# A change to a kernel

A Trainium2 kernel in raw Bass. Each change is traced through the code before it is run; then its result is given, and at the end why.

## The inputs

From the reference program:

~~~python
D_MODEL = 1024
BATCH = 1
SEQ = 512
DEPTH = 2
CHUNK = 64
N_META = 16
N_A_LAYERS = DEPTH // 2
N_B_LAYERS = DEPTH - N_A_LAYERS
S5_GROUP = 16
S5_GROUPS = D_MODEL // S5_GROUP
S5_STATE = 64
S5_MIN_STEP = 1e-3
S5_MAX_STEP = 1e-1
N_HEADS = 16
N_KV_HEADS = 4
HEAD_DIM = 64
GQ = N_HEADS // N_KV_HEADS
WINDOW = 128
WINDOW_CHUNKS = WINDOW // CHUNK
FFN_DIM = 2816
CONV_WIDTH = 3
RMS_EPS = 1e-6
NEG_INF = -1e30
kernel_name = 'yoco_s5_swa_sink_convffn_meta'
_drawn_inputs = setup_inputs
def setup_inputs(seed: int = 0) -> dict:
    key = jax.random.key(seed)
    ks = jax.random.split(key, 24)
    nrm = jax.random.normal
    f32 = jnp.float32
    D, F, G, P, Hc = D_MODEL, FFN_DIM, S5_GROUPS, S5_STATE, S5_GROUP
    qd, kvd = N_HEADS * HEAD_DIM, 2 * N_KV_HEADS * HEAD_DIM
    n_idx = jnp.arange(P, dtype=f32)
    return {
        'x': nrm(ks[0], (BATCH, SEQ, D), f32),
        'meta': nrm(ks[1], (N_META, D), f32),
        's5_norm': 1.0 + 0.02 * nrm(ks[2], (N_A_LAYERS, D), f32),
        's5_lambda_re': -0.5 + 0.01 * nrm(ks[3], (N_A_LAYERS, G, P), f32),
        's5_lambda_im': math.pi * n_idx + 0.01 * nrm(ks[4], (N_A_LAYERS, G, P), f32),
        's5_log_step': jax.random.uniform(ks[5], (N_A_LAYERS, G), f32, math.log(S5_MIN_STEP), math.log(S5_MAX_STEP)),
        's5_b_re': nrm(ks[6], (N_A_LAYERS, G, P, Hc), f32) * (2 * Hc) ** -0.5,
        's5_b_im': nrm(ks[7], (N_A_LAYERS, G, P, Hc), f32) * (2 * Hc) ** -0.5,
        's5_c_re': nrm(ks[8], (N_A_LAYERS, G, Hc, P), f32) * (2 * P) ** -0.5,
        's5_c_im': nrm(ks[9], (N_A_LAYERS, G, Hc, P), f32) * (2 * P) ** -0.5,
        's5_d': nrm(ks[10], (N_A_LAYERS, D), f32),
        's5_w_glu': nrm(ks[11], (N_A_LAYERS, D, 2 * D), f32) * D ** -0.5,
        'kv_norm': 1.0 + 0.02 * nrm(ks[12], (D,), f32),
        'w_kv': nrm(ks[13], (D, kvd), f32) * D ** -0.5,
        'attn_norm': 1.0 + 0.02 * nrm(ks[14], (N_B_LAYERS, D), f32),
        'w_q': nrm(ks[15], (N_B_LAYERS, D, qd), f32) * D ** -0.5,
        'sinks': 0.5 * nrm(ks[16], (N_B_LAYERS, N_HEADS), f32),
        'w_o': nrm(ks[17], (N_B_LAYERS, qd, D), f32) * qd ** -0.5,
        'ffn_norm': 1.0 + 0.02 * nrm(ks[18], (DEPTH, D), f32),
        'ffn_w_up': nrm(ks[19], (DEPTH, D, 2 * F), f32) * D ** -0.5,
        'ffn_conv': nrm(ks[20], (DEPTH, CONV_WIDTH, 2 * F), f32) * CONV_WIDTH ** -0.5,
        'ffn_w_down': nrm(ks[21], (DEPTH, F, D), f32) * F ** -0.5,
        'final_norm': 1.0 + 0.02 * nrm(ks[22], (D,), f32),
    }
def setup_inputs(seed=0):
    import zlib
    import numpy as np
    out = dict(_drawn_inputs(seed))
    spreads = {}
    factors = {'s5_norm': 5.671,
     's5_lambda_re': 8.0,
     's5_b_re': 2.898,
     's5_b_im': 2.92,
     's5_c_re': 2.888,
     's5_c_im': 2.876,
     'kv_norm': 8.0,
     'attn_norm': 8.0,
     'sinks': 4.288,
     'ffn_norm': 2.784,
     'final_norm': 2.825}
    for name, (base, spread) in spreads.items():
        noise = np.random.default_rng([zlib.crc32(name.encode()), seed]).standard_normal(out[name].shape)
        drawn = base * np.exp(spread * noise) if base else spread * noise
        out[name] = __import__('jax').numpy.asarray(drawn.astype(out[name].dtype))
    for name, factor in factors.items():
        out[name] = (out[name] * factor).astype(out[name].dtype)
    return out
~~~

## The kernel

This version passes the check below. Parts that the changes do not touch are left out, as marked.

~~~python
from contextlib import ExitStack
import numpy as np
import concourse.bass as bass
from concourse import mybir
F32 = mybir.dt.float32
F32R = mybir.dt.float32r
I32 = mybir.dt.int32
ACT = mybir.ActivationFunctionType
ALU = mybir.AluOpType
AX = mybir.AxisListType
P = 128
D = 1024
SEQ = 512
META = 16
L = SEQ + META
HALF = L // 2
KD = D // P
FFN = 2816
KF = FFN // P
EPS = 1e-6
G, S, HC = 64, 64, 16
T = 8
NC = L // T
PAIRS = G // 2
POOL_MAPS = 6
V_COL = 512 - 7 * (NC - 1)
SP_ROWS = 5
NV = NC - 1
MID_C = NV // 2
TH = T * HC
CH = 64
# ... lines 32 to 35 left out
HD = 64
HEADS = 16
KVH = 4
HP = HEADS // 2
CONV = 3
LIVE = (META - (CONV - 1)) // 4 * 4
# ... lines 42 to 46 left out
REAL_TOKENS = ((META, MID), (MID, L))
Q_PART = 7
# ... lines 49 to 54 stand in the diff
W_AT = (0, 6, 12, 17)
S_GLU = 0
# ... lines 57 to 59 left out
S_Q = S_KV + 2 * 4
# ... lines 61 to 64 left out
class Chain:
    def __init__(self, eng, sem):
        self.eng, self.sem, self.base, self.moving, self.k = eng, sem, 0, None, 0
    def did(self, ins):
        self.k += 1
        ins.then_inc(self.sem, 1)
        return self.value()
    def value(self):
        v = self.base + self.k
        return v if self.moving is None else self.moving + v
    def wait(self, value):
        self.eng.wait_ge(self.sem, value)
    def sync(self):
        self.eng.wait_ge(self.sem, self.value())
    def link(self, ins):
        self.did(ins)
        self.sync()
# ... lines 82 to 87 left out
def trunk(nc, x, meta, s5_norm, s5_lambda_re, s5_lambda_im, s5_log_step, s5_b_re, s5_b_im, s5_c_re, s5_c_im,
          s5_d, s5_w_glu, kv_norm, w_kv, attn_norm, w_q, sinks, w_o, ffn_norm, ffn_w_up, ffn_conv, ffn_w_down,
          final_norm, out, k_scratch, v_scratch):
    first = (nc.sbuf_base + 31) // 32 * 8
    last = nc.sbuf_usable_end // 4
    def at(name, col, cols, dtype=F32):
        assert first + col + cols <= last, name
        return nc.alloc_sbuf_tensor_at(name, [P, cols], dtype, offset=4 * (first + col))
# ... lines 96 to 98 left out
        def put(self, name, cols, dtype=F32):
# ... lines 100 to 103 left out
    W_RAW, W_SPL = KF * P, 2 * KF * P
    Z_K = 0
    Z_H = Z_K + 632
    Z_RAW = Z_H + KD * L
    Z_SPL = Z_RAW + W_RAW
    Z_A = Z_SPL + W_SPL
    Z_B = Z_A + 2 * KD * L
# ... lines 111 to 113 left out
    ident = z.put("ident", P)
    ones = z.put("ones", P)
    gains = z.put("gains", 7 * KD)
# ... lines 117 to 119 left out
    eps = z.put("eps", 1)
# ... lines 121 to 148 left out
    xc = za.put("xc", T * D)
    x_raw = tiles(at("x_raw", Z_A + KD * L, KD * L), KD)
# ... lines 151 to 153 left out
    u5 = zb.put("u5", G * NC)[:].rearrange("p (g c) -> p g c", g=G)
    cpow = [zb.put(f"cpow{r}", PAIRS * (T + 1) * HC)[:].rearrange("p (q k h) -> p q k h", q=PAIRS, k=T + 1)
            for r in range(2)]
    toep = zb.put("toep", G * TH)[:].rearrange("p (g c) -> p g c", g=G)
    zst = zb.put("zst", 3 * 8 * NC)[:].rearrange("p (u r q c) -> p u r q c", u=3, r=2, q=4)
    Z_ZST = zb.col - 3 * 8 * NC
    ltmp = [at(f"ltmp{n}", Z_ZST + 512 * n, 512) for n in range(2)]
    junk = at("junk", Z_B, 2 * D)
    Z_TOEP = Z_B + G * NC + 2 * PAIRS * (T + 1) * HC
    xn = at("xn", Z_TOEP, G * TH)[:].rearrange("p (g t h) -> p g t h", g=G, t=T)
# ... lines 164 to 167 left out
    after = lambda r: phase[:, :, r, MID_C + 1:NV]
    before = lambda r: phase[:, :, r, 0:MID_C][:, :, ::-1]
# ... lines 170 to 173 left out
    turn8 = zc.put("turn8", PAIRS)
    chunk8 = zc.put("chunk8", MID_C)
    ptmp = zc.put("ptmp", 4 * TH)
    ssq5 = zc.put("ssq5", T)
    rst5 = zc.put("rst5", T)
    dgain = zc.put("dgain", KD)
# ... lines 180 to 184 left out
    pi = zp.put("pm_int", PAIRS, I32)
# ... lines 186 to 189 left out
    lst = zp.put("lst", 2)
    g5row = zp.put("g5row", PAIRS * HC)
# ... lines 192 to 211 stand in the diff
            for r in range(2)]
    bpad = [at(f"bpad{r}", Z_SPL + W_RAW + 1024 * r, PAIRS * 2 * HC)[:].rearrange("p (q g h) -> p q g h", q=PAIRS, g=2)
# ... lines 214 to 254 left out
    with ctx:
        sem = lambda name: ctx.enter_context(nc.semaphore(name))
        slot = [ctx.enter_context(nc.psum_tensor(f"slot{n}", [P, 2, 512], F32)) for n in range(4)]
# ... lines 258 to 262 left out
        raw_landed = [sem(f"raw_landed{b}") for b in range(NB)]
        hi_done, lo_done, slab_used = sem("hi_done"), sem("lo_done"), sem("slab_used")
        act_chain, dve_chain, pool_chain = sem("act_chain"), sem("dve_chain"), sem("pool_chain")
        consts_set, par_in, rows_in, b_in, c_in, g5_in, xt_in = (
# ... lines 267 to 286 stand in the diff
        h_full, glu_x_hi, glu_x_lo = (sem(n) for n in ("h_full", "glu_x_hi", "glu_x_lo"))
        h_copied = [sem(f"h_copied{n}") for n in range(2)]
        glu_sig, glu_mul = sem("glu_sig"), sem("glu_mul")
# ... lines 290 to 312 left out
        PAR = [slot[2][:, 1, n * PAIRS:(n + 1) * PAIRS] for n in range(3)]
# ... lines 314 to 321 stand in the diff
            if name[0] == "y" and name[-1] == "a" and at_bank % 2:
# ... lines 323 to 326 left out
        in_bank = lambda name: slot[2][:, bank_of[name] % 2, :]
# ... lines 328 to 333 left out
        def bank_gone(eng, name):
            n = int(name[1])
            if name[0] == "w":
                eng.wait_ge(win_copied, 2 * n + 1 + "ab".index(name[2]))
            elif name[0] == "g":
# ... lines 339 to 350 stand in the diff
                              gelu_scratch[k].rearrange("(t h) g c -> g h t c", t=T)[g]).then_inc(gy_in[k % 4], 16)
        @block.sync
        def _(sp):
            dma = sp.dma_start
# ... lines 355 to 374 stand in the diff
                    sp.wait_ge(lo_done, split)
                dma(buffer_of(raw_all, buf, nk).rearrange("p (k c) -> p k c", k=nk), src).then_inc(raw_landed[buf], 16)
            def half(w, n, col):
                return w[:, n * KC:(n + 1) * KC, bass.ds(col, P)]
# ... lines 379 to 385 stand in the diff
            def gelu_in(k):
                sp.wait_ge(gy_out[k % 4], 16 * (k // 4 + 1))
# ... lines 388 to 408 stand in the diff
            for n in range(4):
                stream_in(n)
            def two_streams(w, start, turns, other, base):
                with sp.Fori(start, turns) as i:
                    cols = [sp.snap(i * P + c) for c in (0, other)]
                    for n in range(4):
                        split = sp.snap(i * 4 + (base + n - 3))
                        load(n, half(w, n % 2, cols[n // 2]), KC, split)
            def down(w, base):
                with sp.Fori(0, KD) as i:
                    col = sp.snap(i * P)
                    for n in range(4):
                        split = sp.snap(i * 4 + (base + n - 3))
                        load(n, w[:, W_AT[n]:W_AT[n] + DN[n], bass.ds(col, P)], DN[n], split)
            def one_stream(w, tiles, base):
                with sp.Fori(0, tiles // 2) as i:
                    cols = [sp.snap(i * (2 * P) + n * P) for n in range(2)]
# ... lines 426 to 483 left out
        def _(act):
            chain = Chain(act, act_chain)
            run = nc.scalar.activation
            def split(s, buf, landed, nk):
                act.wait_ge(raw_landed[buf], landed)
                act.wait_ge(slab_used, s - (NB - 1))
                run(buffer_of(w_hi_all, buf, nk), buffer_of(raw_all, buf, nk), ACT.Copy).then_inc(hi_done, 1)
            def split_at(base, m, q, nk):
                buf = q % NB
                first = base + q
                if isinstance(m, int):
                    split(first + 4 * m, buf, 4 * (first + 4 * m - buf) + 16, nk)
                else:
# ... lines 497 to 504 stand in the diff
            def kernel_out(b):
# ... lines 506 to 548 stand in the diff
            def input_map(b):
                for r in range(2):
# ... lines 551 to 572 stand in the diff
                run(before(0), after(0), ACT.Copy)
                run(before(1), after(1), ACT.Copy, scale=-1.0)
# ... lines 575 to 628 stand in the diff
                        if n == 2:
                            act.wait_ge(win_pool, 8 - POOL_MAPS)
                            act.wait_ge(win_dve, POOL_MAPS)
                        run(buffer_of(w_hi_all, n, KC), buffer_of(raw_all, n, KC), ACT.Copy).then_inc(hi_done, 1)
# ... lines 633 to 793 left out
        def _(pe):
            mm, tr = nc.tensor.matmul, nc.tensor.transpose
# ... lines 796 to 803 left out
            for t in range(2):
                ins = mm(PAR[2][t * S:(t + 1) * S], lst[0:PAIRS, t:t + 1].to_broadcast([PAIRS, S]),
                         ident[0:PAIRS, 0:PAIRS], start=True, stop=True)
# ... lines 807 to 818 stand in the diff
                    for e in range(KD):
                        ins = mm(slot[1][t * S:(t + 1) * S, r, :].rearrange("p (q d e) -> p e q d", d=2, e=KD)[:, e],
                                 craw[r][:, e, :],
# ... lines 822 to 826 left out
            tr(ROWS[:, 0:7 * KD], grow[0:7 * KD, :], ident[0:7 * KD, 0:7 * KD])
            for n in range(3):
# ... lines 829 to 839 stand in the diff
                ins.then_inc(first_full, 1)
            def input_map(b):
                pe.wait_ge(*((win_dve, b + 1) if b < POOL_MAPS else (win_pool, b + 1 - POOL_MAPS)))
                if b == 0:
                    pe.wait_ge(first_copied, ROWS_COPIED)
                for r in range(2):
                    ps = begin_bank(f"w{b}{'ab'[r]}")
                    for q in range(4):
                        ins = tr(ps[:, q * P:(q + 1) * P], win_t[:, b % 2, r, q].rearrange("p t h -> p (t h)"),
                                 ident[:, :])
                    ins.then_inc(bank_full, 1)
            def additions(b):
                for x in "ab":
                    bank_gone(pe, f"w{b}{x}")
                if b < 2:
                    pe.wait_ge(first_copied, U_COPIED + 7)
                else:
                    pe.wait_ge(z_ready, b - 1)
                for q in range(4):
                    for r in range(2):
                        for t in range(2):
                            col = V_COL + (r * 4 + q) * NV
                            ins = mm(flat(b % 2)[t * S:(t + 1) * S, col:col + NV],
                                     win[b][:, r, q, t * S:(t + 1) * S],
                                     u5[:, 2 * (4 * b + q) + t, 0:NV], start=True, stop=True)
                ins.then_inc(v_full, 1)
            def kernels(b):
                pe.wait_ge(consts_set, 4)
                pe.wait_ge(dsame_ready, b + 1)
# ... lines 869 to 896 stand in the diff
                ps = slot[2 + k % 2]
# ... lines 898 to 904 left out
                tr(ps[:, 0, 0:META], xt_meta[0:META, k * P:(k + 1) * P], ident[0:META, 0:META])
                for n in range(4):
                    col = (META, META + P, 0, P)[n]
# ... lines 908 to 938 stand in the diff
                nk = sum(chunks)
                start, stop = part or (0, nk)
# ... lines 941 to 1163 left out
        def _(dve):
# ... lines 1165 to 1226 left out
            link(tt(lam[1], a["mag"], a["s"], ALU.mult))
            ltmp_of = lambda n: [ltmp[r][:, 0:n * PAIRS].rearrange("p (k q) -> p k q", k=n) for r in range(2)]
# ... lines 1229 to 1234 stand in the diff
            tt(a["cr"], a["n"], a["lr"], ALU.mult)
            tt(a["a"], lam[1], a["li"], ALU.mult)
# ... lines 1237 to 1241 left out
            link(tt(coef[1][:, :], a["ci"], a["d"], ALU.mult))
            dve.wait_ge(consts_set, 3)
# ... lines 1244 to 1256 stand in the diff
            dve.wait_ge(first_full, B_FULL)
            dve.wait_ge(first_full, C_FULL)
            cmul([bbar[r][:, :, :] for r in range(2)], cg, B_RAW,
                 [ltmp[r][:, :].rearrange("p (q h) -> p q h", q=PAIRS) for r in range(2)])
            nc.vector.memset(zst[:, :, :, :, 0:1].rearrange("p u r q c -> p (u r q) c"), 0.0)
            link(nc.vector.memset(rhot[:, :, 0:1], 0.0))
            for r in range(2):
# ... lines 1264 to 1271 stand in the diff
                lp = [own[0][:, r * T * PAIRS:(r + 1) * T * PAIRS].rearrange("p (k q) -> p k q", k=T)
                      [:, T - 1::-1, 4 * b:4 * b + 4].rearrange("p t q -> p q t")[:, :, :, None]
                      .to_broadcast([P, 4, T, HC]) for r in range(2)]
                bb = [bbar[r][:, 4 * b:4 * b + 4, None, :].to_broadcast([P, 4, T, HC]) for r in range(2)]
                tmp = own[1].rearrange("p (q t h) -> p q t h", q=4, t=T)
                o = [win_t[:, b % 2, r] for r in range(2)]
                tt(o[0], lp[0], bb[0], ALU.mult)
                tt(o[1], lp[0], bb[1], ALU.mult)
                link(tt(tmp, lp[1], bb[1], ALU.mult))
                link(tt(o[0], o[0], tmp, ALU.subtract))
# ... lines 1282 to 1290 stand in the diff
                q4 = slice(4 * b, 4 * b + 4)
# ... lines 1292 to 1307 left out
                tt(zst[:, b % 3, :, :, 1:NC], zprod, v, ALU.add).then_inc(z_ready, 1)
            def glu_x_low(k):
                dve.wait_ge(glu_x_hi, k + 1)
# ... lines 1311 to 1322 stand in the diff
                glu_x_low(k)
            for k in (1, 3, 5, 7):
                stream(k)
            def update(p, m, e, g, last_slab):
                dve.wait_ge(slab_used, last_slab)
                first, product = {"dn0": (0, acc_of), "o": (LIVE, live_of), "dn1": (META, real_of)}[p]
# ... lines 1329 to 1492 left out
        def _(pool):
            chain = Chain(pool, pool_chain)
            link = chain.link
            tt, ts, memset = nc.gpsimd.tensor_tensor, nc.gpsimd.tensor_scalar, nc.gpsimd.memset
# ... lines 1497 to 1502 left out
            nc.gpsimd.tensor_copy(pick[0:2, :].rearrange("p (t s) -> p t s", t=2),
                                  ident[0:2, 0:2, None].to_broadcast([2, 2, S])).then_inc(consts_set, 1)
            link(nc.gpsimd.iota(chunk_int[:, :], pattern=[[T, MID_C]], base=T, channel_multiplier=0))
            nc.gpsimd.tensor_copy(chunk8[:, :], chunk_int[:, :]).then_inc(consts_set, 1)
# ... lines 1507 to 1518 stand in the diff
                q4 = slice(4 * b, 4 * b + 4)
                c0 = [cpow[r][:, q4, 0, None, :].to_broadcast([P, 4, T, HC]) for r in range(2)]
                lp = [lpow[r][:, 1:T + 1, q4].rearrange("p k q -> p q k")[:, :, :, None].to_broadcast([P, 4, T, HC])
                      for r in range(2)]
                o = [cpow[r][:, q4, 1:T + 1, :] for r in range(2)]
                tmp = ptmp[:, :].rearrange("p (q k h) -> p q k h", q=4, k=T)
                tt(o[0], c0[0], lp[0], ALU.mult)
                link(tt(tmp, c0[1], lp[1], ALU.mult))
                tt(o[1], c0[1], lp[0], ALU.mult)
                link(tt(o[0], o[0], tmp, ALU.add))
                link(tt(tmp, c0[0], lp[1], ALU.mult))
                tt(o[1], o[1], tmp, ALU.subtract).then_inc(cpow_ready, 1)
                pool.wait_ge(cpow_ready, b + 1)
            def input_maps(b):
# ... lines 1533 to 1541 left out
                link(tt(o[0], o[0], tmp, ALU.subtract))
# ... lines 1543 to 1559 stand in the diff
                tt(buffer_of(w_lo_all, buf, nk), buffer_of(raw_all, buf, nk), f32(buffer_of(w_hi_all, buf, nk)),
                   ALU.subtract).then_inc(lo_done, 1)
# ... lines 1562 to 1699 left out
~~~

## The check

Each version is built for the chip and then run in the instruction-level simulator with its race detector on. The run must end, and the outputs must be finite and agree with the reference within bounds. A version can fail by a data race, a semaphore race, a deadlock, NaN or inf, wrong values, a read of memory that it has not written, or a refusal by the build. The simulator fills memory that was never written with NaN and refuses most reads of bytes that still belong to an earlier tile.

## Change 1, to the kernel above

~~~diff
--- before.py
+++ after.py
@@ -49,6 +49,7 @@
 GRP = 3
 FAR = 1e30
 MAGIC = 1.5 * 2.0 ** 23
+TURN = 6.283185
 NB = 4
 KC = KD // 2
 DN = (6, 6, 5, 5)
@@ -192,20 +193,20 @@
     pick = zp.put("pick", P)
     zh = Zone(Z_H, KD * L)
     rhot = zh.put("rhot", PAIRS * NV)[:].rearrange("p (q c) -> p q c", q=PAIRS)
-    Z_GY = Z_H + 4 * L
-    win_t = at("win_t", Z_GY, 2 * 2 * 4 * TH)[:].rearrange("p (b r q t h) -> p b r q t h", b=2, r=2, q=4, t=T)
-    gy = at("gy", Z_GY, 4 * L)[:].rearrange("p (b n x c) -> p b n x c", b=4, n=4, x=2)
+    win_t = at("win_t", Z_H + 4 * L, 2 * 2 * 4 * TH)[:].rearrange("p (b r q t h) -> p b r q t h", b=2, r=2, q=4, t=T)
+    gy = x_raw.rearrange("p k (n x c) -> p k n x c", n=4, x=2)
     zh = Zone(Z_H, KD * L)
     brow = [zh.put(f"brow{r}", P * HC)[:].rearrange("p (s h) -> p s h", h=HC) for r in range(2)]
     grow = at("grow", Z_SPL + W_RAW + 2048, P)
     crow = at("crow", Z_SPL + W_RAW + 2048 + P, 3 * P)
     sinkrow = at("sinkrow", Z_SPL + W_RAW + 2048 + 4 * P, HEADS)
     pads = lambda zone: [zone + (W_AT[n] + KC) * P for n in range(2)]
-    same = at("same", pads(Z_RAW)[0], TH)
-    dsame = [at(f"dsame{n}", (pads(Z_RAW)[0] + TH, pads(Z_RAW)[1])[n], P) for n in range(2)]
-    zeros = at("zeros", pads(Z_RAW)[1] + P, TH)
-    kern = [at(f"kern{n}", pads(Z_SPL)[n], TH) for n in range(2)]
-    kern_scratch = nc.dram_tensor("kern_scratch", (8, 8, HC, TH), F32, kind="Internal").ap()
+    kern = [at(f"kern{n}", pads(Z_SPL)[n], 2 * TH - HC) for n in range(2)]
+    same = at("same", pads(Z_SPL)[0] + 2 * TH - HC, HC)
+    dsame = [at(f"dsame{n}", col, P) for n, col in enumerate(
+        [pads(Z_RAW)[n] + a * P for n in range(2) for a in range(2)]
+        + [zone + (W_AT[n] + KC) * P for zone in (Z_RAW, Z_SPL) for n in (2, 3)])]
+    kern_scratch = nc.dram_tensor("kern_scratch", (8, 8, HC, 2 * TH - HC), F32, kind="Internal").ap()
     gelu_scratch = nc.dram_tensor("gelu_scratch", (8, P, 8, NC), F32, kind="Internal").ap()
     craw = [at(f"craw{r}", Z_SPL + W_AT[r] * P, KD * S)[:].rearrange("p (e s) -> p e s", e=KD) for r in range(2)]
     bbar = [at(f"bbar{r}", Z_SPL + W_AT[2 + r] * P, PAIRS * HC)[:].rearrange("p (q h) -> p q h", q=PAIRS)
@@ -267,20 +268,19 @@
             sem(n) for n in ("consts_set", "par_in", "rows_in", "b_in", "c_in", "g5_in", "xt_in"))
         x_in = [sem(f"x_in{n}") for n in range(2)]
         first_full, first_copied = sem("first_full"), sem("first_copied")
-        PAR_FULL, GAIN_FULL, B_FULL, C_FULL, ROWS_FULL, U_FULL = range(1, 7)
+        PAR_FULL, GAIN_FULL, C_FULL, ROWS_FULL, B_FULL, U_FULL = range(1, 7)
         C_COPIED, ROWS_COPIED, U_COPIED = 2, 3, 4
         angles_ready, sincos_ready, lpow_ready, args_ready, turns_ready, ssq5_ready, rst5_ready, xn_ready = (
             sem(n) for n in ("angles_ready", "sincos_ready", "lpow_ready", "args_ready", "turns_ready", "ssq5_ready",
                              "rst5_ready", "xn_ready"))
-        bbar_ready, bpad_zero, bpad_ready, rhot_ready = (
-            sem(n) for n in ("bbar_ready", "bpad_zero", "bpad_ready", "rhot_ready"))
+        bbar_ready, bpad_zero, bpad_ready, rhot_ready, kern_zero = (
+            sem(n) for n in ("bbar_ready", "bpad_zero", "bpad_ready", "rhot_ready", "kern_zero"))
         cpow_ready, win_dve, win_pool, dgain_ready, dsame_ready, kern_ready = (
             sem(n) for n in ("cpow_ready", "win_dve", "win_pool", "dgain_ready", "dsame_ready",
                              "kern_ready"))
         bank_full, v_full, z_ready, gy_ready = (sem(n) for n in ("bank_full", "v_full_s5", "z_ready", "gy_ready"))
         win_copied = sem("win_copied")
-        toep_zero = [sem(f"toep_zero{b}") for b in range(4)]
-        toep_in = [sem(f"toep_in{n}") for n in range(4)]
+        toep_in = [sem(f"toep_in{n}") for n in range(6)]
         kern_out = [sem(f"kern_out{n}") for n in range(2)]
         gy_out = [sem(f"gy_out{n}") for n in range(4)]
         gy_in = [sem(f"gy_in{n}") for n in range(4)]
@@ -314,8 +314,9 @@
         ROWS = slot[2][:, 1, P:512]
         GAIN = slot[2][:, 0, :].rearrange("p (q h) -> p q h", q=PAIRS)
         B_RAW = [slot[3][:, r, :].rearrange("p (h q) -> p q h", q=PAIRS) for r in range(2)]
+        ORDER = "w0 w1 w2 g0 w3 g1 w4 g2 w5 g3 y0 g4 y1 g5 y2 w6 g6 y3 w7 g7 y4 y5 y6 y7"
         banks = []
-        for step in ("w0 w1 g0 w2 g1 w3 g2 w4 g3 w5 w6 w7 y0 y1 g4 y2 g5 y3 g6 y4 g7 y5 y6 y7").split():
+        for step in ORDER.split():
             banks += [step] if step[0] == "g" else [step + "a", step + "b"]
         bank_of, at_bank = {}, 0
         for name in banks:
@@ -339,12 +340,13 @@
                 eng.wait_ge(kern_ready, n + 1)
             else:
                 eng.wait_ge(gy_ready, n + 1)
-        TOEP_IN = [(0, T), (0, T), (1, T), (1, T), (0, 2 * T), (1, 2 * T), (2, T), (3, T)]
+        TOEP_IN = (0, 0, 1, 1, 2, 3, 4, 5)
         def kernel_rows(eng, first, last):
             for t in range(T):
                 src = kern_scratch[first:last].rearrange("b g h c -> h (b g) c")
-                eng.dma_start(toep[t * HC:(t + 1) * HC, 8 * first:8 * last, t * HC:TH],
-                              src[:, :, 0:TH - t * HC]).then_inc(toep_in[TOEP_IN[first][0]], 16)
+                eng.dma_start(toep[t * HC:(t + 1) * HC, 8 * first:8 * last, :],
+                              src[:, :, (T - 1 - t) * HC:(2 * T - 1 - t) * HC]
+                              ).then_inc(toep_in[TOEP_IN[first]], 16)
         def gelu_rows(eng, k, groups):
             for g in groups:
                 eng.dma_start(x_raw[g * HC:(g + 1) * HC, k, :].rearrange("h (t c) -> h t c", t=T),
@@ -355,20 +357,16 @@
             dma(lrow[0:PAIRS, :], s5_lambda_re[0].rearrange("(q t) s -> q (t s)", t=2)).then_inc(par_in, 16)
             dma(irow[0:PAIRS, :], s5_lambda_im[0].rearrange("(q t) s -> q (t s)", t=2)).then_inc(par_in, 16)
             dma(lst[0:PAIRS, :], s5_log_step[0].rearrange("(q t) -> q t", t=2)).then_inc(par_in, 16)
-            dma(g5row[0:2, :].rearrange("p (q h) -> p q h", h=HC), s5_norm[0].rearrange("(q t h) -> t q h", t=2, h=HC)
-                ).then_inc(g5_in, 16)
+            for r, c in enumerate((s5_c_re, s5_c_im)):
+                dma(craw[r].rearrange("p e s -> p (e s)"),
+                    c[0].rearrange("g h s -> (g h) s").rearrange("(p e) s -> p (e s)", e=KD)).then_inc(c_in, 16)
+            dma(xc[0:2, :], meta.rearrange("(c t) d -> c (t d)", t=T)).then_inc(x_in[0], 16)
+            for n in range(2):
+                cols = slice(n * T // 2 * D, (n + 1) * T // 2 * D)
+                dma(xc[2:NC, cols], x[0].rearrange("(c t) d -> c (t d)", t=T)[:, cols]).then_inc(x_in[n], 16)
             for r, b in enumerate((s5_b_re, s5_b_im)):
                 dma(brow[r][0:PAIRS].rearrange("p s h -> p (s h)"), b[0].rearrange("(q t) s h -> q (t s h)", t=2)
                     ).then_inc(b_in, 16)
-            for r, c in enumerate((s5_c_re, s5_c_im)):
-                dma(craw[r].rearrange("p e s -> p (e s)"),
-                    c[0].rearrange("g h s -> (g h) s").rearrange("(p e) s -> p (e s)", e=KD)).then_inc(c_in, 16)
-            for n, g in enumerate((ffn_norm[0], kv_norm, attn_norm[0], ffn_norm[1], final_norm, s5_norm[0], s5_d[0])):
-                dma(grow[n * KD:(n + 1) * KD, :], g.rearrange("(k p) -> k p", p=P)).then_inc(rows_in, 16)
-            dma(crow[0:4 * KF, :].rearrange("q (r p) -> q r p", r=3),
-                ffn_conv.rearrange("l t (m p) -> (l t m) p", p=P).rearrange("(r q) p -> q r p", r=3)
-                ).then_inc(rows_in, 16)
-            dma(sinkrow[:, :], sinks[0].partition_broadcast(P)).then_inc(rows_in, 16)
             def load(buf, src, nk, split):
                 if split is not None:
                     sp.wait_ge(hi_done, split)
@@ -379,7 +377,6 @@
             for n in range(4):
                 load(n, half(glu_v, n % 2, n // 2 * D), KC, None)
             def kernel_in(first, last):
-                sp.wait_ge(toep_zero[first // 2], 16)
                 for b in range(first, last):
                     sp.wait_ge(kern_out[b % 2], 16 * (b // 2 + 1))
                 kernel_rows(sp, first, last)
@@ -388,21 +385,18 @@
                 gelu_rows(sp, k, range(SP_ROWS))
             def stream_in(n):
                 dma(xt[:, n * D:(n + 1) * D], x[0, n * P:(n + 1) * P, :]).then_inc(xt_in, 16)
-            sp.wait_ge(consts_set, 4)
             sp.wait_ge(first_full, U_FULL + 7)
-            for b in range(4):
-                dma(toep[:, 16 * b:16 * (b + 1), :], zeros[:, None, :].to_broadcast([P, 16, TH])).then_inc(toep_zero[b], 16)
             kernel_in(0, 2)
             kernel_in(2, 4)
+            kernel_in(4, 5)
             gelu_in(0)
-            kernel_in(4, 5)
+            kernel_in(5, 6)
             gelu_in(1)
+            kernel_in(6, 7)
             gelu_in(2)
-            kernel_in(5, 6)
+            kernel_in(7, 8)
             gelu_in(3)
-            kernel_in(6, 7)
             gelu_in(4)
-            kernel_in(7, 8)
             for k in (5, 6, 7):
                 gelu_in(k)
             dma(xt_meta[0:META, :], meta).then_inc(xt_in, 16)
@@ -497,8 +491,7 @@
                     split(m * 4 + first, buf, m * 16 + (4 * (first - buf) + 16), nk)
             def gelu_out(k):
                 act.wait_ge(gy_ready, k + 1)
-                act.dma_start(gelu_scratch[k].rearrange("p g c -> p (g c)"), gy[:, k % 4].rearrange("p n x c -> p (n x c)")
-                              ).then_inc(gy_out[k % 4], 16)
+                act.dma_start(gelu_scratch[k].rearrange("p g c -> p (g c)"), x_raw[:, k, :]).then_inc(gy_out[k % 4], 16)
             def gelu_in(k):
                 act.wait_ge(gy_out[k % 4], 16 * (k // 4 + 1))
                 gelu_rows(act, k, range(SP_ROWS, 8))
@@ -506,43 +499,44 @@
                 act.wait_ge(kern_ready, b + 1)
                 act.dma_start(kern_scratch[b].rearrange("g h c -> (g h) c"), kern[b % 2][:, :]
                               ).then_inc(kern_out[b % 2], 16)
-            act.wait_ge(par_in, 48)
-            act.dma_start(xc[0:2, :], meta.rearrange("(c t) d -> c (t d)", t=T)).then_inc(x_in[0], 16)
-            for n in range(2):
-                cols = slice(n * T // 2 * D, (n + 1) * T // 2 * D)
-                act.dma_start(xc[2:NC, cols], x[0].rearrange("(c t) d -> c (t d)", t=T)[:, cols]).then_inc(x_in[n], 16)
+            act.dma_start(g5row[0:2, :].rearrange("p (q h) -> p q h", h=HC),
+                          s5_norm[0].rearrange("(q t h) -> t q h", t=2, h=HC)).then_inc(g5_in, 16)
+            for n, g in enumerate((ffn_norm[0], kv_norm, attn_norm[0], ffn_norm[1], final_norm, s5_norm[0], s5_d[0])):
+                act.dma_start(grow[n * KD:(n + 1) * KD, :], g.rearrange("(k p) -> k p", p=P)).then_inc(rows_in, 16)
+            act.dma_start(crow[0:4 * KF, :].rearrange("q (r p) -> q r p", r=3),
+                          ffn_conv.rearrange("l t (m p) -> (l t m) p", p=P).rearrange("(r q) p -> q r p", r=3)
+                          ).then_inc(rows_in, 16)
+            act.dma_start(sinkrow[:, :], sinks[0].partition_broadcast(P)).then_inc(rows_in, 16)
             act.wait_ge(angles_ready, 1)
             run(pm["s"][:, :], pm["a"][:, :], ACT.Sin)
             chain.link(run(pm["c"][:, :], pm["a"][:, :], ACT.Sin, scale=0.5))
             chain.link(run(pm["c"][:, :], pm["c"][:, :], ACT.Square))
             run(pm["c"][:, :], pm["c"][:, :], ACT.Copy, scale=-2.0, bias=1.0).then_inc(sincos_ready, 1)
-            act.wait_ge(consts_set, 1)
-            for t in range(T):
-                if t == 0:
-                    act.wait_ge(x_in[0], 32)
-                if t == T // 2:
-                    act.wait_ge(x_in[1], 16)
-                    act.wait_ge(first_full, C_FULL)
-                    for r in range(2):
-                        run(cpow[r][:, :, 0, :], slot[1][:, r, :].rearrange("p (q h) -> p q h", q=PAIRS), ACT.Copy,
-                            scale=(1.0, -1.0)[r]).then_inc(first_copied, 1)
-                if t >= 2:
-                    chain.wait(chain.value() - 1)
-                chain.did(run(junk[0:NC, (t % 2) * D:(t % 2 + 1) * D], xc[0:NC, t * D:(t + 1) * D], ACT.Square,
-                              accum_out=ssq5[0:NC, t:t + 1]))
-            chain.sync()
-            run(ssq5[0:NC, :], ssq5[0:NC, :], ACT.Sqrt, scale=1.0 / D, bias=eps[0:NC, :]).then_inc(ssq5_ready, 1)
-            act.wait_ge(rst5_ready, 1)
-            for t in range(T):
-                run(xn[0:NC, :, t, :], xc[0:NC, t * D:(t + 1) * D].rearrange("c (g h) -> c g h", g=G), ACT.Copy,
-                    scale=rst5[0:NC, t:t + 1]).then_inc(xn_ready, 1)
+            act.wait_ge(first_full, C_FULL)
+            for r in range(2):
+                run(cpow[r][:, :, 0, :], slot[1][:, r, :].rearrange("p (q h) -> p q h", q=PAIRS), ACT.Copy,
+                    scale=(1.0, -1.0)[r]).then_inc(first_copied, 1)
             act.wait_ge(first_full, ROWS_FULL)
             run(gains[:, :], ROWS[:, 0:7 * KD], ACT.Copy)
             for half in range(2):
                 part = slice(half * CH, (half + 1) * CH)
                 run(sink[part, :], sinkrow[part, :].rearrange("p (a b) -> p a b", b=2)[:, :, half], ACT.Copy)
             run(conv_w[:, :], ROWS[:, 7 * KD:7 * KD + 12 * KF], ACT.Copy).then_inc(first_copied, 1)
-            for b in range(8):
+            def squares(t):
+                if t == 0:
+                    act.wait_ge(x_in[0], 32)
+                if t == T // 2:
+                    act.wait_ge(x_in[1], 16)
+                if t >= 2:
+                    chain.wait(chain.value() - 1)
+                chain.did(run(junk[0:NC, (t % 2) * D:(t % 2 + 1) * D], xc[0:NC, t * D:(t + 1) * D], ACT.Square,
+                              accum_out=ssq5[0:NC, t:t + 1]))
+            def diagonals():
+                act.wait_ge(consts_set, 1)
+                act.wait_ge(dgain_ready, 1)
+                for b in range(8):
+                    run(dsame[b][:, :], ident[:, :], ACT.Copy, scale=dgain[:, b:b + 1]).then_inc(dsame_ready, 1)
+            def input_copy(b):
                 act.wait_ge(first_full, U_FULL + b)
                 run(u5[:, 8 * b:8 * (b + 1), :].rearrange("p (a g) c -> p a (g c)", a=2),
                     slot[b % 2][:, :, 0:4 * NC], ACT.Copy).then_inc(first_copied, 1)
@@ -551,22 +545,27 @@
                     name = f"w{b}{'ab'[r]}"
                     bank_wait(act, name)
                     run(win[b][:, r].rearrange("p q s -> p (q s)"), in_bank(name), ACT.Copy).then_inc(win_copied, 1)
-            def diagonal(b):
-                act.wait_ge(dgain_ready, 1)
-                run(dsame[b % 2][:, :], ident[:, :], ACT.Copy, scale=dgain[:, b:b + 1]).then_inc(dsame_ready, 1)
             def kernels(b):
-                if b >= 2:
+                if b < 2:
+                    act.wait_ge(kern_zero, b + 1)
+                else:
                     act.wait_ge(kern_out[b % 2], 16 * (b // 2))
                 name = f"g{b}"
                 bank_wait(act, name)
-                run(kern[b % 2][:, :], in_bank(name)[:, 0:TH], ACT.Copy).then_inc(kern_ready, 1)
+                run(kern[b % 2][:, TH - HC:], in_bank(name)[:, 0:TH], ACT.Copy).then_inc(kern_ready, 1)
                 kernel_out(b)
-                if b + 2 < 8:
-                    diagonal(b + 2)
+            def padded_b():
+                act.wait_ge(bpad_zero, 1)
+                act.wait_ge(bbar_ready, 1)
+                for r in range(2):
+                    for g2 in range(2):
+                        part = slice(g2 * S, (g2 + 1) * S)
+                        ins = run(bpad[r][part, :, g2, :], bbar[r][part, :, :], ACT.Copy)
+                ins.then_inc(bpad_ready, 1)
             def turns():
                 act.wait_ge(args_ready, 1)
-                run(after(1), after(2), ACT.Sin)
-                chain.link(run(after(0), after(2), ACT.Sin, scale=0.5))
+                run(after(1), after(2), ACT.Sin, scale=-TURN)
+                chain.link(run(after(0), after(2), ACT.Sin, scale=0.5 * TURN))
                 chain.link(run(after(0), after(0), ACT.Square))
                 chain.link(run(after(0), after(0), ACT.Copy, scale=-2.0, bias=1.0))
             def mirror():
@@ -575,54 +574,65 @@
                 run(before(2), after(1), ACT.Copy)
                 run(after(2), after(1), ACT.Copy, scale=-1.0).then_inc(turns_ready, 1)
             def gelu(k):
-                if k >= 4:
-                    act.wait_ge(gy_out[k % 4], 16)
                 for x in range(2):
                     bank_wait(act, f"y{k}{'ab'[x]}")
-                ins = run(gy[:, k % 4].rearrange("p n x c -> p x n c"),
+                ins = run(gy[:, k].rearrange("p n x c -> p x n c"),
                           slot[2][:, :, 0:4 * NC].rearrange("p x (n c) -> p x n c", n=4), ACT.Gelu_apprx_tanh)
                 ins.then_inc(gy_ready, 1)
                 gelu_out(k)
             def glu_operand(k):
                 act.wait_ge(gy_in[k % 4], 16 * 8 * (k // 4 + 1))
-                act.wait_ge(v_full, 5 + k // 2)
+                act.wait_ge(v_full, 5 + (k * L + L - 1) // (8 * P) if k < 7 else 8)
                 run(xg_hi[:, k, :], x_raw[:, k, :], ACT.Copy).then_inc(glu_x_hi, 1)
             def stream(k):
                 act.wait_ge(h_full, k + 1)
-                if k >= 4:
-                    act.wait_ge(gy_out[k % 4], 32)
                 run(h[:, k, 0:META + 2 * P], slot[2 + k % 2][:, 0, 0:META + 2 * P], ACT.Copy)
                 run(h[:, k, META + 2 * P:L], slot[2 + k % 2][:, 1, 0:2 * P], ACT.Copy).then_inc(h_copied[k % 2], 1)
+            for t in range(T // 2):
+                squares(t)
+            diagonals()
+            for t in range(T // 2, T):
+                squares(t)
+            chain.sync()
+            run(ssq5[0:NC, :], ssq5[0:NC, :], ACT.Sqrt, scale=1.0 / D, bias=eps[0:NC, :]).then_inc(ssq5_ready, 1)
+            act.wait_ge(rst5_ready, 1)
+            for t in range(T):
+                run(xn[0:NC, :, t, :], xc[0:NC, t * D:(t + 1) * D].rearrange("c (g h) -> c g h", g=G), ACT.Copy,
+                    scale=rst5[0:NC, t:t + 1]).then_inc(xn_ready, 1)
+            act.wait_ge(xn_ready, T)
             input_map(0)
-            act.wait_ge(bpad_zero, 1)
-            act.wait_ge(bbar_ready, 1)
-            for r in range(2):
-                for g2 in range(2):
-                    part = slice(g2 * S, (g2 + 1) * S)
-                    ins = run(bpad[r][part, :, g2, :], bbar[r][part, :, :], ACT.Copy)
-            ins.then_inc(bpad_ready, 1)
-            diagonal(0)
-            diagonal(1)
+            input_copy(0)
+            input_copy(1)
+            padded_b()
+            input_copy(2)
+            input_copy(3)
             input_map(1)
-            kernels(0)
+            for b in range(4, 8):
+                input_copy(b)
             turns()
             input_map(2)
-            kernels(1)
             mirror()
-            input_map(3)
-            kernels(2)
             act.wait_ge(first_full, B_FULL)
             run(rhot[:, :, 1:NV], rho[:, :, None].to_broadcast([P, PAIRS, NV - 1]), ACT.Copy).then_inc(rhot_ready, 1)
+            kernels(0)
+            input_map(3)
+            kernels(1)
             input_map(4)
+            kernels(2)
+            input_map(5)
             kernels(3)
-            for b in range(5, 8):
-                input_map(b)
             for b in range(8):
-                if b in (4, 5):
-                    kernels(b + 2)
                 gelu(b)
-                if b in (1, 2):
-                    kernels(b + 3)
+                if b == 0:
+                    kernels(4)
+                if b == 1:
+                    kernels(5)
+                if b == 2:
+                    input_map(6)
+                    kernels(6)
+                if b == 3:
+                    input_map(7)
+                    kernels(7)
                 if b == 4:
                     for n in range(NB):
                         act.wait_ge(raw_landed[n], 16)
@@ -807,12 +817,6 @@
             ins.then_inc(first_full, 1)
             pe.wait_ge(g5_in, 16)
             mm(slot[2][:, 0, :], pick[0:2, :], g5row[0:2, :], start=True, stop=True).then_inc(first_full, 1)
-            pe.wait_ge(b_in, 32)
-            for r in range(2):
-                for c in range(HC):
-                    ins = tr(slot[3][:, r, c * PAIRS:(c + 1) * PAIRS], brow[r][0:PAIRS, :, c],
-                             ident[0:PAIRS, 0:PAIRS])
-            ins.then_inc(first_full, 1)
             pe.wait_ge(c_in, 32)
             for r in range(2):
                 for t in range(2):
@@ -829,11 +833,16 @@
                 ins = tr(ROWS[:, 7 * KD + n * 4 * KF:7 * KD + (n + 1) * 4 * KF], crow[0:4 * KF, n * P:(n + 1) * P],
                          ident[0:4 * KF, 0:4 * KF])
             ins.then_inc(first_full, 1)
-            pe.wait_ge(xn_ready, T)
-            pe.wait_ge(first_copied, C_COPIED)
-            for b in range(8):
-                if b >= 2:
-                    pe.wait_ge(first_copied, U_COPIED + b - 2)
+            pe.wait_ge(b_in, 32)
+            for r in range(2):
+                for c in range(HC):
+                    ins = tr(slot[3][:, r, c * PAIRS:(c + 1) * PAIRS], brow[r][0:PAIRS, :, c],
+                             ident[0:PAIRS, 0:PAIRS])
+            ins.then_inc(first_full, 1)
+            def inputs(b):
+                if b == 0:
+                    pe.wait_ge(xn_ready, T)
+                pe.wait_ge(first_copied, U_COPIED + b - 2 if b >= 2 else C_COPIED)
                 for n in range(8):
                     ins = tr(slot[b % 2][:, n // 4, (n % 4) * NC:(n % 4 + 1) * NC],
                              xn[0:NC, 8 * b + n].rearrange("c t h -> c (t h)"), ident[0:NC, 0:NC])
@@ -869,28 +878,30 @@
                 pe.wait_ge(bpad_ready, 1)
                 pe.wait_ge(cpow_ready, b + 1)
                 ps = begin_bank(f"g{b}")
-                mm(ps[:, 0:TH], dsame[b % 2][:, :], same[:, :], start=True, stop=False)
+                rows = lambda n: slice(n * 2 * HC, (n + 1) * 2 * HC)
+                for r in range(2):
+                    for n in range(4):
+                        mm(ps[rows(n), 0:TH], bpad[r][:, 4 * b + n].rearrange("p g h -> p (g h)"),
+                           cpow[r][:, 4 * b + n, 0:T, :].rearrange("p k h -> p (k h)"), start=r == 0, stop=False)
                 for n in range(4):
-                    for r in range(2):
-                        ins = mm(ps[n * 2 * HC:(n + 1) * 2 * HC, 0:TH], bpad[r][:, 4 * b + n].rearrange("p g h -> p (g h)"),
-                                 cpow[r][:, 4 * b + n, 0:T, :].rearrange("p k h -> p (k h)"), start=False,
-                                 stop=r == 1)
+                    ins = mm(ps[rows(n), 0:HC], dsame[b][:, rows(n)], same[:, :], start=False, stop=True)
                 ins.then_inc(bank_full, 1)
             def outputs(k):
-                landed, count = TOEP_IN[k]
-                pe.wait_ge(toep_in[landed], 16 * count)
+                pe.wait_ge(toep_in[TOEP_IN[k]], 16 * T)
                 pe.wait_ge(z_ready, k + 1)
                 ps = [begin_bank(f"y{k}{x}") for x in "ab"]
                 for n in range(4):
-                    o = [ps[x][:, n * NC:(n + 1) * NC] for x in range(2)]
+                    o = lambda x, rows: ps[x][rows, n * NC:(n + 1) * NC]
                     for x in range(2):
                         g = 8 * k + 2 * n + x
-                        mm(o[x], toep[:, g, :], u5[:, g, :], start=True, stop=False)
+                        for rows in (slice(0, S), slice(S, P)):
+                            mm(o(x, rows), toep[:, g, rows], u5[:, g, :], start=True, stop=False)
                     for r in range(2):
                         for x in range(2):
                             part = slice(x * S, (x + 1) * S)
-                            ins = mm(o[x], cpow[r][part, 4 * k + n, 1:T + 1, :].rearrange("p k h -> p (k h)"),
-                                     zst[part, k % 3, r, n, :], start=False, stop=r == 1)
+                            w = cpow[r][part, 4 * k + n, 1:T + 1, :].rearrange("p k h -> p (k h)")
+                            for rows in (slice(0, S), slice(S, P)):
+                                ins = mm(o(x, rows), w[:, rows], zst[part, k % 3, r, n, :], start=False, stop=r == 1)
                             if n == 3 and r == 1:
                                 ins.then_inc(bank_full, 1)
             def stream(k):
@@ -908,31 +919,38 @@
                     ins = tr(ps[:, n // 2, col:col + P], xt[:, n * D + k * P:n * D + (k + 1) * P], ident[:, :])
                 ins.then_inc(h_full, 1)
             input_map(0)
+            for b in range(4):
+                inputs(b)
             input_map(1)
+            for b in range(4, 8):
+                inputs(b)
+            additions(0)
+            input_map(2)
             kernels(0)
-            additions(0)
             additions(1)
-            for b in range(2, 5):
-                input_map(b)
-                kernels(b - 1)
+            input_map(3)
+            kernels(1)
+            input_map(4)
+            kernels(2)
             input_map(5)
-            input_map(6)
+            kernels(3)
             additions(2)
-            input_map(7)
             outputs(0)
             additions(3)
+            kernels(4)
             outputs(1)
-            kernels(4)
             additions(4)
+            kernels(5)
             outputs(2)
-            kernels(5)
+            input_map(6)
             additions(5)
+            kernels(6)
             outputs(3)
+            input_map(7)
             additions(6)
-            kernels(6)
+            kernels(7)
             outputs(4)
             additions(7)
-            kernels(7)
             for k in range(5, 8):
                 outputs(k)
             def slab(s, chunks, buf, dst, x_hi, x_lo, ready=None, part=None, tokens=ALL_TOKENS, used=(1,) * 4):
@@ -1229,6 +1247,7 @@
             for n in (1, 2, 4):
                 cmul([lpow[r][:, n + 1:2 * n + 1, :] for r in range(2)], [lpow[r][:, 1:n + 1, :] for r in range(2)],
                      [lpow[r][:, n:n + 1, :].to_broadcast([P, n, PAIRS]) for r in range(2)], ltmp_of(n))
+            ts(turn8[:, :], turn8[:, :], float(1 / (2 * np.pi)), None, ALU.mult)
             tt(rho[:, :], rho[:, :], rho[:, :], ALU.mult).then_inc(lpow_ready, 1)
             nc.vector.reciprocal(a["d"], a["d"])
             link(ts(a["n"], lam[0], 1.0, None, ALU.subtract))
@@ -1244,13 +1263,12 @@
             dve.wait_ge(first_full, GAIN_FULL)
             link(tt(after(2), turn8[:, :, None].to_broadcast([P, PAIRS, MID_C]),
                     chunk8[:, None, :].to_broadcast([P, PAIRS, MID_C]), ALU.mult))
-            link(ts(after(1), after(2), float(1 / (2 * np.pi)), MAGIC, ALU.mult, ALU.add))
-            link(ts(after(1), after(1), MAGIC, None, ALU.subtract))
-            link(stt(after(2), after(1), -PI2_A, after(2), ALU.mult, ALU.add))
-            link(stt(after(2), after(1), -(PI2_B + PI2_C), after(2), ALU.mult, ALU.add))
-            ts(after(2), after(2), -PI_IN, PI_IN, ALU.max, ALU.min).then_inc(args_ready, 1)
+            link(ts(after(1), after(2), MAGIC, None, ALU.add))
+            stt(after(2), after(1), MAGIC, after(2), ALU.subtract, ALU.subtract).then_inc(args_ready, 1)
             nc.vector.memset(phase[:, :, 0, MID_C], 1.0)
             nc.vector.memset(phase[:, :, 1:3, MID_C], 0.0)
+            dve.wait_ge(ssq5_ready, 1)
+            nc.vector.reciprocal(rst5[0:NC, :], ssq5[0:NC, :]).then_inc(rst5_ready, 1)
             for r in range(2):
                 ins = tt(cg[r], coef[r][:, :, None].to_broadcast([P, PAIRS, HC]), GAIN, ALU.mult)
             link(ins)
@@ -1264,8 +1282,6 @@
                 ins = copy(own[0][:, r * T * PAIRS:(r + 1) * T * PAIRS], lpow[r][:, 0:T, :].rearrange("p k q -> p (k q)"))
             ins.then_inc(bbar_ready, 1)
             dve.wait_ge(bbar_ready, 1)
-            dve.wait_ge(ssq5_ready, 1)
-            nc.vector.reciprocal(rst5[0:NC, :], ssq5[0:NC, :]).then_inc(rst5_ready, 1)
             def in_map(b):
                 if b >= 2:
                     bank_wait(dve, f"w{b - 2}b")
@@ -1282,9 +1298,10 @@
                 link(tt(tmp, lp[1], bb[0], ALU.mult))
                 tt(o[1], o[1], tmp, ALU.add).then_inc(win_dve, 1)
                 dve.wait_ge(win_dve, b + 1)
-            for b in range(POOL_MAPS):
-                in_map(b)
             def states(b):
+                if b == 0:
+                    dve.wait_ge(turns_ready, 1)
+                    dve.wait_ge(rhot_ready, 1)
                 dve.wait_ge(v_full, b + 1)
                 if b >= 1:
                     dve.wait_ge(z_ready, b)
@@ -1311,12 +1328,10 @@
                 tt(xg_lo[:, k, :], x_raw[:, k, :], f32(xg_hi[:, k, :]), ALU.subtract).then_inc(glu_x_lo, 1)
             def stream(k):
                 dve.wait_ge(h_full, k + 1)
-                if k >= 4:
-                    dve.wait_ge(gy_out[k % 4], 32)
                 copy(h[:, k, 0:META + 2 * P], slot[2 + k % 2][:, 0, 0:META + 2 * P])
                 copy(h[:, k, META + 2 * P:L], slot[2 + k % 2][:, 1, 0:2 * P]).then_inc(h_copied[k % 2], 1)
-            dve.wait_ge(turns_ready, 1)
-            dve.wait_ge(rhot_ready, 1)
+            for b in range(POOL_MAPS):
+                in_map(b)
             for b in range(8):
                 states(b)
             for k in range(KD):
@@ -1507,12 +1522,15 @@
             for r in range(2):
                 ins = memset(bpad[r], 0.0)
             ins.then_inc(bpad_zero, 1)
-            memset(zeros[:, :], 0.0)
-            link(memset(same[:, :], 0.0))
+            for n in range(2):
+                memset(kern[n][:, 0:TH - HC], 0.0).then_inc(kern_zero, 1)
             blocks = ident[:, :].rearrange("p (g h) -> p g h", g=8)
-            for n in range(6):
-                link(tt(same[:, 0:HC], blocks[:, 0] if n == 0 else same[:, 0:HC], blocks[:, n + 1], ALU.add))
-            tt(same[:, 0:HC], same[:, 0:HC], blocks[:, 7], ALU.add).then_inc(consts_set, 1)
+            link(tt(same[:, :], blocks[:, 0], blocks[:, 1], ALU.add))
+            for n in range(2, 7):
+                link(tt(same[:, :], same[:, :], blocks[:, n], ALU.add))
+            tt(same[:, :], same[:, :], blocks[:, 7], ALU.add).then_inc(consts_set, 1)
+            pool.wait_ge(first_copied, ROWS_COPIED)
+            tt(dgain[:, :], gains[:, 5 * KD:6 * KD], gains[:, 6 * KD:7 * KD], ALU.mult).then_inc(dgain_ready, 1)
             pool.wait_ge(lpow_ready, 1)
             pool.wait_ge(first_copied, C_COPIED)
             def output_maps(b):
@@ -1543,17 +1561,13 @@
                 link(tt(tmp, lp[1], bb[0], ALU.mult))
                 tt(o[1], o[1], tmp, ALU.add).then_inc(win_pool, 1)
                 pool.wait_ge(win_pool, b + 1 - POOL_MAPS)
-            for b in range(2):
+            for b in range(6):
                 output_maps(b)
-            pool.wait_ge(first_copied, ROWS_COPIED)
-            tt(dgain[:, :], gains[:, 5 * KD:6 * KD], gains[:, 6 * KD:7 * KD], ALU.mult).then_inc(dgain_ready, 1)
-            output_maps(2)
-            output_maps(3)
             pool.wait_ge(bbar_ready, 1)
             input_maps(6)
             input_maps(7)
-            for b in range(4, 8):
-                output_maps(b)
+            output_maps(6)
+            output_maps(7)
             bank_wait(pool, "g7")
             def low(s, buf, nk):
                 pool.wait_ge(hi_done, s + 1)
~~~

### Trace

1. Hunks in order.
 - Constants: adds TURN.
 - Layout: `gy` becomes a view of `x_raw`; `kern` is 240 columns, `same` 16, `dsame` eight tiles, `kern_scratch` 240 wide; `zeros` goes.
 - Semaphores: `first_full` numbering, `kern_zero`, six `toep_in`, no `toep_zero`.
 - Banks: new ORDER of slot[2]; new TOEP_IN; full-width Toeplitz rows.
 - SP and ACT: queues swap loads; the `gy_out` waits of `gelu` and `stream` go; the ACT order is rewritten.
 - PE: C, ROWS, B order; `kernels` and `outputs` split by partitions.
 - DVE: phase in turns, earlier `rst5`. Pool: `kern` zeroing, earlier `dgain`, new map order.

2. Layout. `pads` gives offsets (0+4)*128=512 and (6+4)*128=1280, each with 256 free columns. `kern` takes 512..752 and 1280..1520; `same` takes 752..768. craw is 0..512 and 768..1280, bbar 1536..2048 and 2176..2688. The single pads are 16*128=2048..2176 and 21*128=2688..2816, which miss bbar. Four `dsame` fill the Z_RAW double pads, two its single pads, two those of Z_SPL. The first weight loads have nk=KC=4, so they stop before every pad. Tiles placed by left-out lines cannot be checked.

3. Toeplitz. Is the zero part right? Kernel data sits in columns 112..240 after 112 zeros. For t=0 the slice is 112:240, the whole kernel; t=3 takes 64:192, 48 zeros then 80 values; t=7 takes 0:128, 112 zeros then 16 values. That equals the former offset copy onto zeros. The zeros come from `memset(kern[n][:, 0:TH - HC], 0.0).then_inc(kern_zero, 1)`, and ACT waits `kern_zero, b + 1` before its DMA of `kern[b]`. Later turns write only `TH - HC:` and wait `kern_out`. Closed.

4. `toep_in`. kernel_in(0,2) issues 8 DMAs, 128 increments, and `16 * T` is 128; entries 2 to 5 get 8 DMAs each. No semaphore is shared between batches. The toep bytes lie over xn; SP waits `U_FULL + 7`, after the last transposes of xn.

5. `first_full`. PE increments PAR 1, GAIN 2, C 3, ROWS 4, B 5, then inputs 6..13. `range(1, 7)` names them so. ACT increments `first_copied` 1,2 for C, 3 for ROWS, 4..11 for the copies. inputs(2) waits 4, which is copy 0; additions(0) waits 11. DVE writes win_t (over brow1) after B_FULL, and ACT writes rhot (over brow0) after B_FULL. Consistent.

6. Banks. ORDER is w0 w1 w2 g0 w3 g1 w4 g2 w5 g3 y0 g4 y1 g5 y2 w6 g6 y3 w7 g7 y4..y7. PE calls begin_bank in that order, and ACT drains it: maps 0,1,2, kernels 0, map 3, kernels 1, map 4, kernels 2, map 5, kernels 3, gelu 0, kernels 4, and so on to kernels 7, gelu 4. Numbers: w5 at 13,14, g3 at 15, y0 at 16,17, g4 at 18, y1 moved to 20,21. Each `bank_full` increment keeps that order, with x=a before x=b in `outputs`.

7. Deadlock? PE input_map(0) needs `win_dve` 1 and `first_copied` 3. DVE first waits `ssq5_ready`, which needs ACT's squares and `diagonals`, thus `dgain`, thus ROWS copied; ACT copies ROWS before the squares, and the printed PE code reaches ROWS without needing in_map. ACT copies inputs 0 and 1 before `padded_b`, so PE passes inputs(2) and inputs(3). in_map(5) needs w3b, before which PE needs no states. additions(2) needs states(0), after the in_maps. Pool does six output maps first, then input maps 6 and 7, and output map 6 before kernels(6) needs it. SP's kernel_in(5,6) follows gelu_in(0), while kernels(5) comes after gelu(1); no cycle.

8. PSUM in `kernels`. For r=0 each n starts its own 32-partition quadrant, r=1 adds, and the diagonal adds into columns 0:16. The Trainium skill's PSUM page says `first_mm` clears bank × written quadrants, so the starts are independent. `same` was zero beyond 16 columns, so the value is the same. Columns 16..128 get no stop of their own; that page says last_mm has no observable effect on hardware.

9. PSUM in `outputs`. Halves 0..64 and 64..128 start separate quadrants of one bank; n+1's start clears only bits of finished columns. x=0 and x=1 write different banks, so the K=64 row tiles do not meet in one bank. The last matmul carries the increment; the TensorE page says matmuls complete in program order. Closed.

10. Phase. `turn8` is scaled to turns once, followed by many linked DVE instructions before its read. after(2) becomes (round − x); Sin with −TURN gives sin of the fraction. |argument| is at most 0.5*6.283185=3.1415925, below pi. The half-angle square removes its sign. Correct.

11. `gy` in `x_raw`. x_raw covers columns 4224..8448 of Z_A, over the tail of xc. xc is last read by the xn copies, and ACT waits `xn_ready, T` before gelu. gelu_in(k) overwrites row k only after the `gy_out` wait, when the outgoing DMA has read it. 4*2*66=528 matches L.

12. `gy_out` sharing. gelu_out(0) and gelu_out(4) both increment `gy_out[0]`, and `act.wait_ge(gy_out[k % 4], 16)` is gone. Can gelu_in(0)'s wait for 16 be met by a mixture? The DMA page warns that two DMAs in flight on one semaphore do that. PE reaches outputs(4) with toep_in[2], which SP issues before gelu_in(0), so SP gives no order. The order must come from ACT, whose calls of `gelu_in` and `glu_operand` are left out.

13. A neighbour bears on step 12. `gy_in[0]` is likewise shared by k=0 and k=4, waited at 128 in `glu_operand(0)`, and SP's gelu_in(4) is gated by gelu_out(4). For that count to be unmixed in the passing version, ACT must run glu_operand(0) before gelu_out(4), and glu_operand(0) needs gelu_in(0) finished, hence gy_out[0] at 16. The new `v_full` bounds, 5 for k=0, 6 for k=1 and 8 for k=6, also fit operands interleaved early. This makes the dropped wait redundant in all likelihood, without printed proof.

14. `glu_operand` bound: (528k+527)//1024 gives 0,1,1,2,2,3,3, and k=7 is capped at 8. Monotone and reachable. The removed `stream` waits protected gy inside h, which is no longer there.

15. Weighing. No certain fault is found. The riskiest access is the second use of `gy_out[k % 4]`, a possible semaphore race if the unseen ACT calls come after gelu(4). The riskiest new data access, the Toeplitz zeros, is closed by `act.wait_ge(kern_zero, b + 1)`. The forecast is a pass, with the semaphore race as the main alternative.

Verdict before the run: it passes the check (chance of passing: 70 in 100).

### Result

The version passed the check. It also gave the right result on a Trainium2 chip.

## Why change 1 passed

A near version failed with a data race:

~~~text
RaceCondition: Single-core race (core 0)
WRITE(win0_68) without proper synchronization with prior op READ(xc_66) which is Activation instruction #42, but this WRITE is only synchronized with Activation instructions through #37.
Prior Instruction I-804 : ACT Activation out=[dt.float32@xn_84_set+64:[[8192, 66], [128, 64], [1, 16]]] in=[dt.float32@xc_66_set+4096:[[8192, 66], [1, 1024]], 0, dt.float32@rst5_98_set+4:[[8, 66], [1, 1]], 0] func=ActivationFunctionType.Copy  update:S[xn_ready]++1
[cut]
~~~

From that version to this one (the hunks that bear on the fault; 8 others are left out):

~~~diff
--- before.py
+++ after.py
@@ -600,4 +600,5 @@
                 run(xn[0:NC, :, t, :], xc[0:NC, t * D:(t + 1) * D].rearrange("c (g h) -> c g h", g=G), ACT.Copy,
                     scale=rst5[0:NC, t:t + 1]).then_inc(xn_ready, 1)
+            act.wait_ge(xn_ready, T)
             input_map(0)
             input_copy(0)
~~~

The weakest place is ACT's new order: `input_map(0)` now runs before `input_copy(0)`. Its copy writes `win[0]`, which the near version's message shows sharing bytes with `xc`, still read by the eight `xn` copies. The placement of `win` is left out.

The near version lacked only the guard in that place. The message names the pair: the write of `win0_68` against I-804, Activation #42, a read of `xc_66`. Its offsets (4096 elements into `xc`, 64 into `xn`, 4 into `rst5`) make it the t=4 copy. The write was ordered only through #37. The printed chain explains why: `bank_wait` for w0 leads through PE and `win_dve` to DVE, which waited `ssq5_ready`, signalled before the `xn` copies.

`act.wait_ge(xn_ready, T)` covers all eight copies, since each increments `xn_ready`. In the earlier kernel, `act.wait_ge(first_full, U_FULL + b)` stood ahead of `input_map(0)`, and PE reached that count only after `pe.wait_ge(xn_ready, T)`.

The rule, that an Activation instruction's earlier read needs proper synchronization before a later one's overlapping write, comes from the message. The Trainium skill's TensorE page calls ScalarE's queue strict FIFO; whether the near version would go wrong on a chip was not run.

The trace in hindsight. The forecast was right, but the deciding hazard was only brushed. Step 11 quoted the wait on `xn_ready`, yet tied it to gelu's `x_raw`, not to the earlier `win[0]` write; step 15 ranked other accesses riskiest.

Step 12 is false in "The order must come from ACT, whose calls": before `gelu(4)`, `kernels(6)` waits `kern_out[0]` at 48, so kernel 4's DMA, queued after `gelu_out(0)`, has landed. By the DMA page's strongly ordered increments on 16 engines, `gelu_out(0)` has too, likely. Its "so SP gives no order" falls by the same argument: SP's `kernel_in(4, 5)`, which feeds `outputs(4)`, also waits `kern_out[0]` at 48.

Step 13 is unproven in "ACT must run glu_operand(0) before gelu_out(4)": the printed part of the loop has no such call before `gelu(4)`, and the lines that follow it are left out. It rested on a guess.

The pass settles the `gy_out` doubt for the checker only.

To carry over. When a reorder moves an engine's write ahead of the waits that had ordered its own earlier reads through another engine, check whether the destination shares bytes with those reads and which remaining wait covers the last of them.
